# A change to a kernel

A Trainium2 kernel in raw Bass. Each change is traced through the code before it is run; then its result is given, and at the end why.

## The inputs

From the reference program:

~~~python
D_MODEL = 1024
BATCH = 1
SEQ = 128
DEPTH = 1
DEC_BATCH = 1
DEC_SEQ = 1024
PAST_LEN = 128
GRID_W = 64
D_FOURIER = 512
N_FOURIER_GROUPS = 8
FOURIER_GROUP = D_FOURIER // N_FOURIER_GROUPS
D_RWKV = D_MODEL - D_FOURIER
HEAD_SIZE = 64
N_RWKV_HEADS = D_RWKV // HEAD_SIZE
DECAY_LORA = 64
ICLR_LORA = 64
GATE_LORA = 128
D_RWKV_IN = 3 * D_RWKV + 2 * DECAY_LORA + 2 * ICLR_LORA + GATE_LORA
D_IN = D_FOURIER + D_RWKV_IN
D_FF = 2816
N_MOD = 9
RMS_EPS = 1e-6
GN_EPS = 64e-5
kernel_name = 'hybrid_fnet_rwkv7_diffusion_step'
_drawn_inputs = setup_inputs
def setup_inputs(seed: int = 0) -> dict:
    key = jax.random.key(seed)
    ks = jax.random.split(key, 32)
    f32 = jnp.float32
    def nrm(k, shape, s):
        return jax.random.normal(k, shape, f32) * s
    def unif(k, shape, lo, hi):
        return jax.random.uniform(k, shape, f32, lo, hi)
    L = DEPTH
    st_shape = (DEC_BATCH, DEPTH, N_RWKV_HEADS, HEAD_SIZE, HEAD_SIZE)
    return {
        'x_prompt': nrm(ks[0], (BATCH, SEQ, D_MODEL), 1.0),
        'x_sample': nrm(ks[1], (DEC_BATCH, DEC_SEQ, D_MODEL), 1.0),
        'state_fwd': nrm(ks[2], st_shape, 0.5),
        'state_bwd': nrm(ks[3], st_shape, 0.5),
        'c': nrm(ks[4], (DEC_BATCH, D_MODEL), 1.0),
        'c_ctx': nrm(ks[5], (D_MODEL,), 1.0),
        'w_mod': nrm(ks[6], (L, D_MODEL, N_MOD * D_MODEL), 0.5 * D_MODEL ** -0.5),
        'b_mod': nrm(ks[7], (L, N_MOD * D_MODEL), 0.02),
        'norm_g': 1.0 + nrm(ks[8], (L, 3, D_MODEL), 0.05),
        'ffn_w_gate': nrm(ks[9], (L, 2, D_MODEL, D_FF), D_MODEL ** -0.5),
        'ffn_w_up': nrm(ks[10], (L, 2, D_MODEL, D_FF), D_MODEL ** -0.5),
        'ffn_w_down': nrm(ks[11], (L, 2, D_FF, D_MODEL), D_FF ** -0.5),
        'w_in': nrm(ks[12], (L, D_MODEL, D_IN), D_MODEL ** -0.5),
        'shift_mu': unif(ks[13], (L, D_RWKV_IN), 0.2, 0.8),
        'decay_w0': unif(ks[14], (L, 2, D_RWKV), -6.0, -1.0),
        'decay_w2': nrm(ks[15], (L, 2, DECAY_LORA, D_RWKV), 0.5 * DECAY_LORA ** -0.5),
        'iclr_a0': nrm(ks[16], (L, 2, D_RWKV), 0.1),
        'iclr_a2': nrm(ks[17], (L, 2, ICLR_LORA, D_RWKV), 0.5 * ICLR_LORA ** -0.5),
        'gate_g2': nrm(ks[18], (L, GATE_LORA, D_RWKV), GATE_LORA ** -0.5),
        'k_k': 0.85 + nrm(ks[19], (L, D_RWKV), 0.05),
        'k_a': 1.0 + nrm(ks[20], (L, D_RWKV), 0.05),
        'r_k': nrm(ks[21], (L, D_RWKV), 0.1),
        'ln_x_w': 1.0 + nrm(ks[22], (L, D_RWKV), 0.05),
        'ln_x_b': nrm(ks[23], (L, D_RWKV), 0.02),
        'w_out': nrm(ks[24], (L, D_MODEL, D_MODEL), D_MODEL ** -0.5),
        'final_norm': 1.0 + nrm(ks[25], (D_MODEL,), 0.05),
    }
def setup_inputs(seed=0):
    import zlib
    import numpy as np
    out = dict(_drawn_inputs(seed))
    spreads = {}
    factors = {'state_fwd': 8.0, 'state_bwd': 8.0, 'ln_x_w': 8.0, 'ln_x_b': 34.479}
    for name, (base, spread) in spreads.items():
        noise = np.random.default_rng([zlib.crc32(name.encode()), seed]).standard_normal(out[name].shape)
        drawn = base * np.exp(spread * noise) if base else spread * noise
        out[name] = jnp.asarray(drawn.astype(out[name].dtype))
    for name, factor in factors.items():
        out[name] = (out[name] * factor).astype(out[name].dtype)
    return out
~~~

## The kernel

This version passes the check below. Parts that the changes do not touch are left out, as marked.

~~~python
from collections import namedtuple
from contextlib import ExitStack
from itertools import count
import numpy as np
import concourse.bass as bass
from concourse import mybir
ALU = mybir.AluOpType
ACT = mybir.ActivationFunctionType
F32 = mybir.dt.float32
F32R = mybir.dt.float32r
BF16 = mybir.dt.bfloat16
P = 128
D = 1024
KD = D // P
TS = 1024
TP = 128
T = TS + TP
NT = T // P
NC = 3
CW = T // NC
# ... lines 21 to 26 left out
NP = DH // P
HS = 64
NCH = T // HS
SCH = TS // HS
# ... lines 31 to 66 left out
        self.sem, self.names, self.n = sem, list(names), 0
# ... lines 68 to 73 left out
    def wait(self, eng, name):
        eng.wait_ge(self.sem, self.count[name])
# ... lines 76 to 99 left out
def keep_clock(pe, sb, out, columns, n=1):
    for _ in range(n):
        pe.matmul(out[:, 0:columns], sb["cst"][:, C_ID:C_ID + P], sb["cst"][:, 0:columns], start=True, stop=True)
# ... lines 103 to 109 left out
def open_stage(nc, io, sb):
    W = NMOD // 3
    with Stage(nc) as st, nc.psum_tensor("op_ps0", [P, 8, 512], F32) as ps, \
# ... lines 113 to 120 left out
        x_in, w_in = [st.sem(f"x_in{t}") for t in range(NT)], [st.sem(f"w_in{n}") for n in range(W)]
        c_zero = st.sem("c_zero")
        pe_t = Steps(st.sem("pe_s"), ["prm", "bias"] + [f"x{n}" for n in range(2 * NT)] +
                     [f"{name}{j}" for j in range(W) for name in ("sum", "turn")])
        dve_t = Steps(st.sem("dve_s"), ["prm", "bias"] + [f"x{n}" for n in range(0, 2 * NT, 2)] + ["c"] +
                      [name for j in range(W) for name in [f"sum{j}"] + [f"quad{j}_{q}" for q in range(4)] + [f"mod{j}"]] +
                      ["b", "sc", "g", "h"])
# ... lines 128 to 134 left out
        with st.block() as block:
            @block.sync
            def _(sp):
# ... lines 138 to 141 left out
                for j in range(W):
                    sp.dma_start(w[:, j, :, :], wsrc[:, :, j * D:(j + 1) * D]).then_inc(w_in[j], 16)
# ... lines 144 to 171 left out
            def _(pe):
# ... lines 173 to 190 left out
                for j in range(W):
                    pe.wait_ge(w_in[j], 16)
# ... lines 193 to 259 left out
class Modulation:
    COLS, BLOCKS = 768, 8
    def __init__(self, st, io, sb, tmp, ps):
        flat = tmp.rearrange("p a t -> p (a t)")
        self.sb, self.ps, self.w = sb, ps[:, 0:2 * self.COLS // P], flat[:, 0:self.COLS]
        self.acc = flat[:, self.COLS:3 * self.COLS].rearrange("p (s n) -> p s n", s=2)
        self.src = io["w_mod"].rearrange("l (k p) n -> p (l k) n", p=P)
        self.w_in, self.used, self.summed, self.kept = st.sem("mod_in"), st.sem("mod_used"), st.sem("mod_summed"), st.sem("mod_kept")
        self.steps = Steps(st.sem("mod_fix"), ["b", "sc", "g", "h"])
    def load(self, act, g, k):
# ... lines 270 to 273 left out
        act.dma_start(self.w, self.src[:, k, bass.ds(g * self.COLS + (NMOD // 3 * D - self.COLS), self.COLS)]).then_inc(self.w_in, 16)
    def slice(self, dve, g, k, vectors=(0, 1)):
        for s in vectors:
            if s == vectors[0]:
                dve.wait_ge(self.w_in, g * (16 * KD) + (16 * (k + 1) - 16 * KD))
# ... lines 279 to 296 left out
    def keep(self, dve, g):
        dve.wait_ge(self.summed, g - 1)
        n = self.COLS // P
        dve.tensor_scalar(self.sb["mod"][:, bass.ds(g * n + (NMOD // 3 * KD - 2 * n), n), :],
# ... lines 301 to 306 left out
        self.sb, self.order, self.ring, self.acc, self.ps = sb, order, ring, acc, ps
# ... lines 308 to 310 left out
        self.pe_t = Steps(st.sem("stat_pe"), [f"sum{c}" for c in range(NC)])
        self.act_t = Steps(st.sem("stat_act"), [f"sq{c}_{k}" for c, k in order] + ["root"])
        self.dve_t = Steps(st.sem("stat_dve"), [f"acc{c}_{k}" for c, k in rest] + ["mean", "inv"])
# ... lines 314 to 342 left out
class Norm:
    def __init__(self, st, sb, i, h_hi, h_lo, nrm, wide, ps, banks):
        self.sb, self.i, self.h_hi, self.h_lo, self.nrm, self.wide, self.ps, self.banks = sb, i, h_hi, h_lo, nrm, wide, ps, banks
        names = lambda name, c: [f"{name}{c}_{k}" for k in range(KD)]
        self.pe_t = Steps(st.sem("norm_pe"), [f"wide{c}" for c in range(NC)])
        self.act_t = Steps(st.sem("norm_act"), [x for c in range(NC) for x in names("hi", c)])
        self.dve_t = Steps(st.sem("norm_dve"), [f"wide{c}" for c in range(NC)] + [x for c in range(NC) for x in self.chunk(c)])
# ... lines 350 to 358 left out
    def ready(self, eng, c):
# ... lines 360 to 389 left out
    def dve_chunk(self, dve, c, behind={}):
        def lower(k):
            self.act_t.wait(dve, f"hi{c}_{k}")
            for s, a, b in parts(c):
                cols = slice(c * CW + a, c * CW + b)
                last = dve.scalar_tensor_tensor(self.h_lo[:, k, cols], self.temp(c, k)[:, a:b],
                                                self.shift(k, s), self.h_hi[:, k, cols].bitcast(F32), ALU.add, ALU.subtract)
# ... lines 397 to 411 left out
def ffn_stage(nc, io, sb, f, h_hi, h_lo):
# ... lines 413 to 415 left out
    with Stage(nc) as st, nc.psum_tensor(f"ff_ps{f}", [P, 8, 512], F32) as ps, \
# ... lines 417 to 432 left out
        def unit_src(g, u):
            if u in (D0, D1):
                return io["ffn_w_down"][0, f, bass.ds((g * 2 + (u - D0)) * P, P), :]
            src = io["ffn_w_gate"] if u in (G0, G1) else io["ffn_w_up"]
            m = u // 2
            return src[0, f].rearrange("(k p) n -> p k n", p=P)[:, :, bass.ds((g * 2 + m) * P, P)]
        def unit_dst(t, u, slot):
            return t[:, slot, :] if u in (D0, D1) else t[:, slot, :].rearrange("p (k n) -> p k n", k=KD)
        with st.block() as block:
# ... lines 442 to 456 left out
            def _(pe):
                def group(g, first, last_one=False, rest=None):
                    if first:
                        norm.pe(pe)
                    for t in range(TILES):
                        c, m = t // 2, t % 2
                        cols = slice(c * CW, (c + 1) * CW)
                        for which, base, free, done in ((G0, 0, gate_free, gate_done), (U0, 2, up_free, up_done)):
# ... lines 465 to 468 left out
                            for k in range(KD):
# ... lines 470 to 472 left out
                                last = mm3(pe, ps[:, base + t % 2, 0:CW], w_hi[:, u, ks], w_lo[:, u, ks],
                                           h_hi[:, k, cols], h_lo[:, k, cols], k == 0, k == KD - 1)
# ... lines 475 to 477 left out
                    for n in range(DOWNS):
# ... lines 479 to 484 left out
                        for m in range(2):
                            os = slice(o * P, (o + 1) * P)
                            cols = slice(c * CW, (c + 1) * CW)
                            last = mm3(pe, ps[:, 4 + n % DB, 0:CW], w_hi[:, D0 + m, os], w_lo[:, D0 + m, os],
                                       hid_hi[:, m, cols], hid_lo[:, m, cols], m == 0, m == 1)
# ... lines 490 to 560 left out
            def _(dve):
# ... lines 562 to 611 left out
                norm.ready(dve, NC - 1)
# ... lines 613 to 632 left out
def project_stage(nc, io, sb, h_hi, h_lo, zd, u):
    RAW = 2
    with Stage(nc) as st, nc.psum_tensor("pj_ps", [P, 8, 512], F32) as ps, \
# ... lines 636 to 644 left out
        wsrc = io["w_in"][0].rearrange("(k p) n -> p k n", p=P)
# ... lines 646 to 649 left out
        def load(sp, i, slot):
            col = (i + NU) * P if not isinstance(i, int) or i < NZ else (i - NZ) * P
            sp.dma_start(raw[:, slot, :].rearrange("p (k n) -> p k n", k=KD), wsrc[:, :, bass.ds(col, P)])\
              .then_inc(raw_in[slot], 16)
        with st.block() as block:
            @block.sync
            def _(sp):
                def store(i, b):
                    sp.wait_ge(shifted, i + 1)
                    dst = zd[bass.ds(i, 1), :, :].rearrange("a p t -> p (a t)")
                    sp.dma_start(dst, zo[:, b, :]).then_inc(z_out[b], 16)
# ... lines 661 to 678 left out
            def _(pe):
                def chunk(i, b, c, first=False):
                    cols = slice(c * CW, (c + 1) * CW)
# ... lines 682 to 684 left out
                    for k in range(KD):
# ... lines 686 to 688 left out
                        last = mm3(pe, ps[:, 4 * b + c, 0:CW], w_hi[:, b, ks], w_lo[:, b, ks],
                                   h_hi[:, k, cols], h_lo[:, k, cols], k == 0, k == KD - 1)
# ... lines 691 to 737 left out
            def _(dve):
# ... lines 739 to 752 left out
                def z_tile(i, b, stored):
                    m = mu[:, bass.ds(i, 1), :].rearrange("p a j -> p (a j)")
# ... lines 755 to 765 left out
                    for n, (dst, src, j) in enumerate(adds):
                        dve.wait_ge(own, i * ADDS + (n + 1))
                        ins = dve.scalar_tensor_tensor(dst, src, m[:, j:j + 1], dst, ALU.mult, ALU.add)
# ... lines 769 to 788 left out
def fourier_stage(nc, io, sb, u, md, xd, rw, zd, cleared):
    H = TS // 2
    HT = H // P
    with Stage(nc) as st, nc.psum_tensor("fo_ps", [P, 8, 512], F32) as ps, \
# ... lines 793 to 802 left out
        pe_t = Steps(st.sem("pe_s"), ["p0", "p1", "h"] + TOK + ["prompt", "mid"] + [f"{n}{j}" for j in range(NP) for n in "SC"])
        dve_t = Steps(st.sem("dve_s"), ["zero", "first", "e", "o"] + [n for n in TOK if n[0] == "e"] + ["mid"] +
                      [f"{n}{j}" for j in range(NP) for n in ("plus", "minus")])
        act_t = Steps(st.sem("act_s"), ["p0", "p1", "h"] + [n for n in TOK if n[0] == "o"] + ["prompt"] +
                      [f"S{j}" for j in range(NP)])
        with st.block() as block:
            @block.sync
            def _(sp):
# ... lines 811 to 815 left out
                for dst, name in ((rw.w2, "decay_w2"), (rw.a2, "iclr_a2")):
                    sp.dma_start(dst[:, :], io[name][0].rearrange("d i n -> (d i) n")[:, 0:P]).then_inc(weights_in, 16)
# ... lines 818 to 918 left out
def output_stage(nc, io, sb, rw, md, xd):
# ... lines 920 to 926 left out
    with Stage(nc) as st, nc.psum_tensor("op_ps", [P, 8, 512], F32) as ps, \
# ... lines 928 to 937 left out
        dve_t = Steps(st.sem("dve_s"), ["y", "centre", "w0", "w1", "var", "m0", "inv", "wide", "m1", "m2", "norm0", "norm1", "m3",
                                        "norm2", "m4", "bonus", "m5", "gate", "m6", "m7"] +
                      [n for o in range(KD) for n in [f"x{o}_{c}" for c in range(NC)] + [f"w{o + 2}"] * (o + 2 < KD)])
        pe_t = Steps(st.sem("pe_s"), ["mean", "gate", "var", "root0", "root1", "root2"] +
                     [f"o{o}_{c}" for o in range(KD) for c in range(NC)])
        wsrc = io["w_out"][0].rearrange("(k p) n -> p k n", p=P)
        with st.block() as block:
# ... lines 945 to 997 left out
            def _(pe):
                def product(o, c, k):
                    ks, cols = slice(k * P, (k + 1) * P), slice(c * CW, (c + 1) * CW)
                    return mm3(pe, ps[:, (o * NC + c) % 8, 0:CW], w_hi[:, o % 2, ks], w_lo[:, o % 2, ks],
                               m_hi[:, k, cols], m_lo[:, k, cols], k == 0, k == KD - 1)
# ... lines 1003 to 1099 left out
class Rwkv:
    def __init__(self, nc, last):
# ... lines 1102 to 1104 left out
        self.w2, self.a2, self.g2 = kept("w2", [P, P]), kept("a2", [P, P]), kept("g2", [P, P])
# ... lines 1106 to 1110 left out
    def others(self, nc, ctx):
# ... lines 1112 to 1120 left out
        self.bk = sbuf("bk", [P, 2, NCH, 2, HS])
        self.gr = sbuf("gr", [P, 2, 2, NCH, 2 * HS])
        self.bt = sbuf("bt", [P, 2, NCH, P])
        self.sv = sbuf("sv", [P, 2, 2, NCH, HS])
        wt = sbuf("wt", [P, 2, 2, NCH, HS])
        self.pc = sbuf("pc", [P, 2, NCH])
# ... lines 1127 to 1134 left out
def by_chunk(t):
    return t.rearrange("p (c n) -> p c n", c=NCH)
def reverse(t, d):
    return t[:, ::-1] if d else t
def head_sums(pe, sb, ps, x, tiles=range(NT)):
    for t in tiles:
        last = pe.matmul(ps[:, 2 * t:2 * t + 2], x[:, t * P:(t + 1) * P], sb["cst"][:, C_BLK:C_BLK + P:HS],
                         start=True, stop=True)
    return last
def spread(pe, sb, ps, wide, c):
    for t in range(NC):
        last = pe.matmul(ps[:, t * P:(t + 1) * P], wide[:, (c * NC + t) * P:(c * NC + t + 1) * P],
                         sb["cst"][:, C_ID:C_ID + P], start=True, stop=True)
    return last
def widen(eng, wide, inv):
    return eng.tensor_copy(wide.rearrange("p (u n) -> p u n", n=HS), inv[:, :].unsqueeze(2).to_broadcast([P, 2 * NT, HS]))
PP = {n: i for i, n in enumerate(("w0_0", "w0_1", "a0_0", "a0_1", "k_k", "k_a", "r_k", "ln_w", "ln_b", "one_ka"))}
PREP_PE = {0: ("a0_0", ), 1: ("a0_1", ), 2: ("ss_0", "ss_1"), 3: ("ss_2", ), 4: ("a0_2", ), 5: ("w0_0", ), 6: ("w0_1", ),
           7: ("kk_0", ), 8: ("kk_1", ), 9: ("kk_2", ), 10: ("w0_2", ), 11: ("a1_0", ), 12: ("a1_1", ), 13: ("a1_2", ),
           14: ("w1_0", ), 15: ("w1_1", ), 16: ("w1_2", )}
PREP_ACT = {2: ("kda0_0", ), 3: ("kda0_1", ), 4: ("sqrt", ), 6: ("kda0_2", ), 13: ("kda1_0", ), 14: ("kda1_1", ), 15: ("kda1_2", )}
PREP_DVE = {3: (("ss_0", "ss_1"), ("kd0_0", )), 4: (("ss_2", ), ("kd0_1", )), 5: ((), ("inv", )), 6: (("wide", ), ()),
            7: (("kd0_2", ), ("scan0_0", )), 8: (("kk_0", ), ("scan0_1", )), 9: (("kk_1", ), ()), 10: (("kk_2", ), ("ak0_0", )),
            11: (("ak0_1", ), ("scan0_2", )), 12: (("ak0_2", ), ()), 13: (("ak1_0", ), ()), 14: (("kd1_0", ), ("ak1_1", )),
            15: (("kd1_1", ), ("ak1_2", )), 16: (("kd1_2", ), ("scan1_0", )), 17: (("scan1_1", ), ("scan1_2", ))}
class Prep:
    ITEMS = [name for i in sorted(PREP_PE) for name in PREP_PE[i]]
    def __init__(self, st, io, sb, rw, zd, p, ps, weights=True):
        self.weights = weights
        self.io, self.sb, self.rw, self.zd, self.p, self.ps = io, sb, rw, zd, p, ps
        self.z_in, self.w_in = [st.sem(f"z_in{n}") for n in range(3)], [st.sem(f"w_in{n}") for n in range(2)]
        self.pe_t = Steps(st.sem("prep_pe"), self.ITEMS)
        self.act_t = Steps(st.sem("prep_act"), ["kraw", "sq"] + [x for i in range(NCH) for x in self.act_names(i)])
        self.dve_t = Steps(st.sem("prep_dve"), ["pn", "ka1"] + [x for i in range(NCH) for slot in range(2) for x in self.dve_names(i, slot)])
    def items(self, i):
        return list(PREP_PE.get(i, ()))
    def act_names(self, i):
        out = [x for x in self.items(i) if x[0] in "wa"]
        return out + list(PREP_ACT.get(i, ()))
    def dve_names(self, i, slot):
        return list(PREP_DVE.get(i, ((), ()))[slot])
    def of(self, name):
        return (self.act_t if name[0] in "wa" else self.dve_t)
# ... lines 1178 to 1188 stand in the diff
        for name in self.items(i):
            n = self.ITEMS.index(name)
            if n >= 2:
                before = self.ITEMS[n - 2]
                self.of(before).wait(pe, before)
            bank = self.ps[:, n % 2, :]
            if name.startswith("ss"):
                self.act_t.wait(pe, "sq")
                j = int(name[-1])
                last = head_sums(pe, self.sb, bank, rw.sq[:, :], range(j * NC, (j + 1) * NC))
            else:
                c = int(name[-1])
                if name[0] in "wa":
                    d, which = int(name[1]), "wa".index(name[0])
                    rows = slice(HS * d, HS * d + HS)
                    if self.weights:
                        pe.wait_ge(self.w_in[which], 16)
                    last = pe.matmul(bank[:, 0:CW], (rw.w2, rw.a2)[which][rows, :], rw.lora[rows, which, c * CW:(c + 1) * CW],
                                     start=True, stop=True)
                else:
                    self.dve_t.wait(pe, "wide")
                    last = spread(pe, self.sb, bank, rw.sq[:, :], c)
            self.pe_t.did(name, last)
    def act(self, act, i):
        rw, t = self.rw, self.act_t
        if i == 0:
            act.wait_ge(self.z_in[1], 16)
            self.dve_t.wait(act, "ka1")
            t.did("kraw", act.activation(rw.kk[:, :], rw.rkv[:, 1, :], ACT.Identity, scale=self.par("k_k")))
            t.wait(act, "kraw")
            t.did("sq", act.activation(rw.sq[:, :], rw.kk[:, :], ACT.Square))
        for name in self.act_names(i):
            if name == "sqrt":
                self.dve_t.wait(act, "ss_2")
                t.did(name, act.activation(rw.inv[:, :], rw.inv[:, :], ACT.Sqrt))
            elif name.startswith("kda"):
                d, c = int(name[3]), int(name[-1])
                cs = slice(c * NCH // NC, (c + 1) * NCH // NC)
# ... lines 1227 to 1229 left out
            else:
                d, c = int(name[1]), int(name[-1])
                self.pe_t.wait(act, name)
                dst = (rw.sw if name[0] == "w" else rw.ai)[d]
                t.did(name, act.activation(dst[:, c * CW:(c + 1) * CW], self.ps[:, self.ITEMS.index(name) % 2, 0:CW],
                                           ACT.Sigmoid, bias=self.par(f"{name[0]}0_{d}")))
    def dve_head(self, dve):
        at, t = PRM["w0"][0], self.dve_t
        t.did("pn", dve.tensor_copy(
            self.rw.pn[:, 0:9].unsqueeze(2),
            self.sb["prm"][:, at:at + 36].rearrange("p (n f) -> p n f", f=4)[:, :, bass.ds(self.p, 1)]))
        t.wait(dve, "pn")
        t.did("ka1", dve.tensor_scalar(self.par("one_ka"), self.par("k_a"), -1.0, 1.0, ALU.mult, ALU.add))
    def dve(self, dve, i, slot):
        rw, t = self.rw, self.dve_t
        for name in self.dve_names(i, slot):
            kind, c = name.split("_") if "_" in name else (name, "0")
            c, d = int(c), int(kind[-1]) if kind[-1].isdigit() else None
            cols, cs = slice(c * CW, (c + 1) * CW), slice(c * NCH // NC, (c + 1) * NCH // NC)
            if kind == "ss":
                self.pe_t.wait(dve, name)
                six = slice(c * 2 * NC, (c + 1) * 2 * NC)
                ins = dve.tensor_scalar(rw.inv[:, six], self.ps[:, self.ITEMS.index(name) % 2, six], 1e-24, None, ALU.max)
# ... lines 1253 to 1258 left out
            elif kind == "kk":
                self.pe_t.wait(dve, name)
                ins = dve.tensor_tensor(rw.kk[:, cols], self.ps[:, self.ITEMS.index(name) % 2, 0:CW], rw.kk[:, cols], ALU.mult)
            elif kind[:2] == "kd":
                self.act_t.wait(dve, f"kda{d}_{c}")
                ins = dve.tensor_tensor(rw.bk[:, d, cs, 1, :], rw.bk[:, d, cs, 1, :], by_chunk(rw.rkv[:, 1, :])[:, cs], ALU.mult)
            elif kind[:2] == "ak":
                t.wait(dve, f"kk_{c}")
                self.act_t.wait(dve, f"a{d}_{c}")
                ins = dve.tensor_tensor(rw.bk[:, d, cs, 0, :], by_chunk(rw.ai[d])[:, cs], by_chunk(rw.kk[:, :])[:, cs], ALU.mult)
            else:
                self.act_t.wait(dve, f"w{d}_{c}")
                ins = dve.tensor_tensor_scan(reverse(rw.sw[d][:, cols], d), rw.reset[:, 0:CW], reverse(rw.sw[d][:, cols], d), 0.0,
                                             ALU.mult, ALU.add)
            t.did(name, ins)
def diagonal(dram, h):
    step = BI * T + BI
    v = dram[h * HS * T:h * HS * T + HS // BI * step].rearrange("(b q) -> b q", q=step)[:, 0:BI * T]
    return v.rearrange("b (i c n) -> b i c n", i=BI, n=HS)[:, :, :, 0:BI]
Programs = namedtuple("Programs", "powers sync gpsimd tensor vector scalar spe_t sdve_t sact_t prep out_s")
def rw_pair(st, ps, io, sb, rw, zd, md, nd, ud, utd, p, front, ready):
    done, more = front is not None, p + 1 < NP
    GC, NU = 3, 6
    NG, NB, LANES = NCH // GC, NCH // NU, 2 * 2 * NCH
    G1 = 2 * NG
    rows_of = [slice(HS * h, HS * h + HS) for h in range(2)]
    work, ident = rw.work, sb["cst"][:, C_ID:C_ID + P]
    rkv = rw.rkv[:, :, :].rearrange("p n t -> p (n t)")
    raw = [by_chunk(work[:, d * T:(d + 1) * T]) for d in range(2)]
    zs = raw
    lane = lambda n: work[0:LANES, 2 * T + n * 512:2 * T + (n + 1) * 512].rearrange("p (k i j) -> p k i j", k=2, i=BI)
    ni, wi, wit, tmp = (lane(0), lane(1)), (lane(2), lane(3)), (lane(4), lane(5)), lane(6)
    spare = rw.bt[:, 1, :, :].rearrange("p c n -> p (c n)")
    noff = [by_chunk(spare[:, d * T:(d + 1) * T]) for d in range(2)]
    f = [by_chunk(rw.rkv[:, n, :]) for n in range(2)]
    x, xt, r1 = rw.x, rw.xt, rw.xt
    at = rw.bk[:, :, :, 0, :]
    y, yb, rows = rw.y[:, :], work[:, 2 * T:3 * T], rw.kk[:, :]
    cols = lambda t, c: t[:, c * CW:(c + 1) * CW]
# ... lines 1298 to 1304 stand in the diff
    post = lambda k, n: many(k, 0, 0, n) if done else []
    jobs = many("n", 0, 0, NB) + many("n", 1, 0, NB) + many("g", 0, 0, G1) + many("v", 0, 0, NG)
    jobs += [("s", 0, 0)] + many("b", 0, 0, NG) + many("a", 0, 0, NB) + many("z", 0, 0, NB) + post("mean", NC)
    jobs += many("f", 0, 0, NB) + many("g", 1, 0, 2) + many("w", 0, 0, NB) + many("g", 1, 2, 6) + many("q", 0, 0, NB)
    jobs += post("var", 1) + many("g", 1, 6, 10) + many("x", 0, 0, NB) + many("g", 1, 10, G1)
    jobs += many("u", 0, 0, 2 * NB) + post("rstd", NC) + many("f", 1, 0, NB) + many("z", 1, 0, NB) + many("y", 0, 0, NB) + post("gate", NC)
    jobs += many("b", 1, 0, NG) + many("w", 1, 0, NB) + many("a", 1, 0, NB) + many("q", 1, 0, NB) + many("rkk", 0, 0, NC)
    jobs += many("x", 1, 0, NB) + many("u", 1, 0, 2 * NB) + many("y", 1, 0, NB)
    name = lambda k, d, n: f"{k}{d}_{n}"
    on_act = lambda k, d, n: k in ("n", "v", "s", "b", "a", "z", "f", "q", "y") or k == "u" and n % 2 == 0
    on_dve = lambda k, d, n: k in ("n", "g", "w", "x", "mean", "var", "rstd", "gate", "rkk") or k == "u" and n % 2 == 1
    names = lambda k, d, a, b: [name(*job) for job in many(k, d, a, b)]
    inv_of = lambda d, a, b: [f"{k}{d}_{r}" for r in range(a, b) for k in ("times", "minus")]
    share = [0, 1, 2, 3, 5]
    act_of = lambda k, d: [name(*job) for job in jobs if job[:2] == (k, d) and on_act(*job)]
    odd = lambda d: [name("u", d, n) for n in range(1, 2 * NB, 2)]
    dve_names = ["pc0", "first0", "A0", "B0", "pc1", "first1", "A1", "B1", "K0", "R0"] + ["y"] * done
    dve_names += names("n", 0, 0, NB) + names("n", 1, 0, NB) + names("g", 0, 0, 8)
    for n in range(4):
        dve_names += inv_of(0, share[n], share[n + 1]) + [name("g", 0, 8 + n)]
    dve_names += inv_of(0, share[4], BI - 1) + ["t0"] + inv_of(1, 0, BI - 1) + ["t1", "K1", "R1"]
    dve_names += names("mean", 0, 0, NC * done) + names("g", 1, 0, 2) + names("w", 0, 0, NB) + names("g", 1, 2, 6)
    dve_names += names("var", 0, 0, done) + names("g", 1, 6, 10) + names("x", 0, 0, NB) + names("g", 1, 10, G1)
    dve_names += ["inv", "wide"] * done + ["rk0"] + odd(0) + names("rstd", 0, 0, NC * done) + names("bonus", 0, 0, NC * done)
    dve_names += names("gate", 0, 0, NC * done) + names("w", 1, 0, NB) + ["rk1"] + names("rkk", 0, 0, NC) + names("x", 1, 0, NB) + odd(1)
    dve_names += ["pp"]
    act_names = ["P0", "iP0", "P1", "iP1"] + act_of("n", 0) + act_of("n", 1) + act_of("v", 0) + act_of("s", 0) + act_of("b", 0)
    act_names += act_of("a", 0) + act_of("z", 0) + act_of("f", 0) + names("sq", 0, 0, NC * done) + act_of("q", 0) + ["sqrt"] * done
    act_names += act_of("u", 0) + act_of("f", 1) + act_of("z", 1) + names("affine", 0, 0, NC * done) + act_of("y", 0)
    act_names += act_of("b", 1) + act_of("a", 1) + act_of("q", 1) + act_of("u", 1) + act_of("y", 1)
    pe_t = Steps(st.sem("pe_s"), [name(*job) for job in jobs])
    dve_t = Steps(st.sem("dve_s"), dve_names)
    act_t = Steps(st.sem("act_s"), act_names)
    pool_t = Steps(st.sem("pool_s"), ["zero", "one"])
    n_out, n_in, u_out, u_in, t_out, t_in = ([st.sem(f"{n}{d}") for d in range(2)]
                                             for n in ("n_out", "n_in", "u_out", "u_in", "t_out", "t_in"))
    y_out, s_in, g_in, out_s = st.sem("y_out"), st.sem("s_in"), st.sem("g_in"), st.sem("out_s")
    bank = {job: n % 8 for n, job in enumerate(jobs)}
    spe_t = Steps(st.sem("spe_s"), [x for i in range(NCH) for x in (f"S{i}_0", f"S{i}_1", *[f"Y{i - 1}"] * (i > 0), f"M{i}",
                                                              *["st"] * (i == NPC + 1))] + [f"Y{NCH - 1}"])
    sdve_t = Steps(st.sem("sdve_s"), ["zero"] + [x for i in range(NCH) for x in
                                                 [f"S{i}_0", f"S{i}_1"] + [f"M{i}_0", f"M{i}_1"]])
    sact_t = Steps(st.sem("sact_s"), [x for i in range(NCH) for x in [f"Y{i}"] + ["st"] * (i == NPC)])
    spool_t = Steps(st.sem("spool_s"), [f"mp{i}_{d}" for i, d in SD])
    prep = Prep(st, io, sb, rw, zd, p + 1, ps[:, 6:8, :]) if more else None
    def copied(eng, k, d, n):
        if on_act(k, d, n):
            act_t.wait(eng, name(k, d, n))
        if on_dve(k, d, n):
            dve_t.wait(eng, name(k, d, n))
    def sync(sp):
        flat = lambda t, d: t[d][0:P * T].rearrange("(p t) -> p t", t=T)
        lanes = lambda t, h, b: t[(2 * h + b // 2) * NCH:(2 * h + b // 2 + 1) * NCH, b % 2]
        blocks = lambda t, h, b: diagonal(t, h)[b].rearrange("i c j -> c i j")
        HB = [(h, b) for h in range(2) for b in range(HS // BI)]
        def there(d):
            act_t.wait(sp, name("n", d, NB - 1))
            sp.dma_start(flat(nd, d), work[:, d * T:(d + 1) * T]).then_inc(n_out[d], 16)
            sp.wait_ge(n_out[d], 16)
            dve_t.wait(sp, "y" if done else "R0")
            for h, b in HB:
                sp.dma_start(lanes(ni[d], h, b), blocks(nd[d], h, b)).then_inc(n_in[d], 16)
        def back(d):
            dve_t.wait(sp, f"minus{d}_{BI - 2}")
            for h, b in HB:
                sp.dma_start(blocks(ud[d], h, b), lanes(wi[d], h, b)).then_inc(u_out[d], 16)
            dve_t.wait(sp, f"t{d}")
            for h, b in HB:
                sp.dma_start(blocks(utd[d], h, b), lanes(wit[d], h, b)).then_inc(t_out[d], 16)
            act_t.wait(sp, "iP1")
            sp.wait_ge(t_out[d], 16 * len(HB))
            sp.dma_start(xt[d].rearrange("p c n -> p (c n)"), flat(utd, d)).then_inc(t_in[d], 16)
            sp.wait_ge(u_out[d], 16 * len(HB))
            sp.dma_start(x[d].rearrange("p c n -> p (c n)"), flat(ud, d)).then_inc(u_in[d], 16)
        for d, key in enumerate(("state_fwd", "state_bwd")):
            sp.dma_start(rw.st[:, d, :], io[key][0, 0, bass.ds(p * 2, 2), :, :].rearrange("h v k -> (h v) k"))\
              .then_inc(s_in, 16)
        there(0)
# ... lines 1383 to 1388 stand in the diff
        if done:
            dve_t.wait(sp, name("gate", 0, NC - 1))
            sp.dma_start(md[bass.ds(p + (NP - 1), 1), :, :].rearrange("a p t -> p (a t)"), y).then_inc(y_out, 16)
        if more:
            pe_t.wait(sp, name("x", 1, NB - 1))
            dve_t.wait(sp, name("rkk", 0, NC - 1))
            prep.sync(sp)
            for sem in prep.z_in + prep.w_in:
                sp.wait_ge(sem, 16)
        sact_t.wait(sp, "st")
        for d, key in enumerate(("state_f", "state_b")):
            sp.dma_start(io[key][0, 0, bass.ds(p * 2, 2), :, :].rearrange("h v k -> (h v) k"), rw.m0[:, d, :])\
              .then_inc(out_s, 16)
        for d in range(2):
            sp.wait_ge(t_in[d], 16)
            sp.wait_ge(u_in[d], 16)
        sp.wait_ge(s_in, 32)
        sp.wait_ge(g_in, 16)
        if done:
            sp.wait_ge(y_out, 16)
        sp.wait_ge(out_s, 32)
    def gpsimd(pool):
        both = work[0:LANES, 2 * T + 1024:2 * T + 2048]
        dve_t.wait(pool, "y" if done else "R0")
        pool_t.did("zero", pool.memset(both, 0.0))
        pool_t.wait(pool, "zero")
        pool_t.did("one", pool.memset(both.rearrange("p (k i) -> p k i", i=BI * BI)[:, :, ::BI + 1], 1.0))
        if done:
            dve_t.wait(pool, "inv")
            dve_t.wait(pool, "wide")
        for i, d in SD:
            c = order[d][i]
            if i:
                sdve_t.wait(pool, f"M{i - 1}_{d}")
            else:
                sdve_t.wait(pool, "zero")
            spool_t.did(f"mp{i}_{d}", pool.tensor_scalar(rw.mp[:, d, :], old(i, d), rw.pc[:, d, c:c + 1], None, ALU.mult))
    def tensor(pe):
        def heads(out, q, w, v):
            for j in range(NU):
                for h in range(2):
                    last = pe.matmul(out[rows_of[h], j * HS:(j + 1) * HS], w(rows_of[h], h, q * NU + j),
                                     v(rows_of[h], h, q * NU + j), start=True, stop=True)
            return last
        def pair(k, d, q, count, one):
            for j in range(count):
                for h in range(2):
                    ins = one(ps[:, bank[k, d, 2 * q + h], :], rows_of[h], h, q * count + j, j)
                    if j == count - 1:
                        pe_t.did(name(k, d, 2 * q + h), ins)
        if done:
            front.sact_t.wait(pe, f"Y{NCH - 1}")
            front.sdve_t.wait(pe, f"M{NCH - 1}_1")
        else:
            for sem in ready.z_in:
                pe.wait_ge(sem, 16)
        ready.act_t.wait(pe, f"w1_{NC - 1}")
        for n, (k, d, q) in enumerate(jobs):
            if n >= 8:
                copied(pe, *jobs[n - 8])
            out = ps[:, n % 8, :]
            if k in ("g", "u") and q % 2 == 0:
                continue
            if k == "g":
                if q == 1:
                    dve_t.wait(pe, f"R{d}")
                pair(k, d, q // 2, GC, lambda out, rows, h, c, j: pe.matmul(
                    out[:, j * P:(j + 1) * P], rw.bk[rows, d, c, :, :].rearrange("p b n -> p (b n)"),
                    rw.ar[rows, d, :, c * HS:(c + 1) * HS], start=True, stop=True))
                continue
            if k == "u":
                copied(pe, "x", d, q // 2)
                copied(pe, "z", d, q // 2)
                pair(k, d, q // 2, NU, lambda out, rows, h, c, j: pe.matmul(
                    out[0:HS, j * HS:(j + 1) * HS], x[d][rows, c, :], zs[d][rows, c, :], start=True, stop=True))
                continue
            if k == "n":
                if q == 0:
                    dve_t.wait(pe, f"B{d}")
                last = heads(out, q, lambda rows, h, c: rw.bk[rows, d, c, 0, :],
                             lambda rows, h, c: rw.ar[rows, d, 0, c * HS:(c + 1) * HS])
            elif k in ("b", "v"):
                if k == "b" and d and q == 0:
                    pe_t.wait(pe, name("f", 1, NB - 1))
                for j in range(GC):
                    c = q * GC + j
                    src = rw.bk[:, d, c, :, :].rearrange("p b n -> p (b n)") if k == "b" else \
                        rkv[:, 2 * T + (c - 1) * HS:2 * T + (c + 1) * HS]
                    last = pe.transpose(out[:, j * P:(j + 1) * P], src, ident)
            elif k == "s":
                pe.wait_ge(s_in, 32)
                for h in range(2):
                    for dd in range(2):
                        last = pe.matmul(out[rows_of[h], dd * HS:(dd + 1) * HS], rw.st[rows_of[h], dd, :],
                                         ident[rows_of[h], rows_of[h]], start=True, stop=True)
# ... lines 1484 to 1512 left out
            elif k in ("mean", "rkk"):
                dve_t.wait(pe, "y" if k == "mean" else "rk1")
                for x_ in (y, ) if k == "mean" else (rw.sq, rw.kk):
                    last = pe.matmul(out[:, 0:CW], sb["cst"][:, C_BLK:C_BLK + P], cols(x_, q),
# ... lines 1517 to 1523 left out
            else:
                last = pe.matmul(out[:, 0:CW], rw.g2[:, :], cols(rw.lora[:, 2, :], q), start=True, stop=True)
# ... lines 1526 to 1533 left out
                                 old(i, d)[rows_of[h]], start=True, stop=True)
            spe_t.did(f"S{i}_{d}", last)
        def m_part(i, d):
            c = order[d][i]
            sdve_t.wait(pe, f"S{i}_{d}")
            for h in range(2):
                last = pe.matmul(ps[rows_of[h], 4, d * HS:(d + 1) * HS], rw.bt[:, d, c, HS * h:HS * h + HS],
                                 rw.sv[:, d, h, c, :], start=True, stop=True)
            if d:
                spe_t.did(f"M{i}", last)
        def y_part(i):
            if i:
                sact_t.wait(pe, "st" if i == NPC + 1 else f"Y{i - 1}")
            out = lambda d, h: ps[rows_of[h], 5, d * HS:(d + 1) * HS]
            for d in range(2):
                c = order[d][i]
                for h in range(2):
                    pe.matmul(out(d, h), old(i, d)[rows_of[h]], rw.ar[rows_of[h], d, 1, c * HS:(c + 1) * HS],
                              start=d == 0, stop=False)
            for d in range(2):
                c = order[d][i]
                for h in range(2):
                    last = pe.matmul(out(d, h), rw.sv[:, d, h, c, :], rw.gr[:, d, h, c, HS:2 * HS], start=False, stop=d == 1)
            spe_t.did(f"Y{i}", last)
        for i in range(NCH):
            for d in range(2):
                s_part(i, d)
            if i:
                y_part(i - 1)
            else:
                keep_clock(pe, sb, ps[:, 4, P:3 * P], 2 * P, 2)
            for d in range(2):
                m_part(i, d)
            if i == NPC + 1:
                sact_t.wait(pe, f"Y{NPC}")
                for h in range(2):
                    for d in range(2):
# ... lines 1571 to 1580 stand in the diff
        out = ps[:, bank[k, d, q], 0:GC * P]
        six = out.rearrange("p (c n) -> p c n", c=NU)
        cs = slice(q * NU, (q + 1) * NU)
        if k == "n":
            last = copy(raw[d][:, cs, :], six)
        elif k == "b":
            last = copy(rw.bt[:, d, q * GC:(q + 1) * GC, :], out.rearrange("p (c n) -> p c n", c=GC))
        elif k == "v":
            src = out[HS:P].rearrange("p (c h n) -> p h c n", c=GC, h=2)
            for dd in range(2):
                for h in range(2):
                    last = copy(rw.sv[HS:P, dd, h, q * GC:(q + 1) * GC, :], src[:, h])
        elif k == "a":
            last = copy(at[:, d, cs, :], six)
        elif k == "s":
            if done:
                eng.wait_ge(front.out_s, 32)
            for h in range(2):
                last = copy(rw.m0[rows_of[h], :, :], out[rows_of[h], 0:P].rearrange("p (d n) -> p d n", d=2))
        elif k == "z":
            if q == 0:
                eng.wait_ge(n_out[d], 16)
            last = copy(zs[d][:, cs, :], six)
        elif k == "f":
            if d == 0 and q == 0:
                dve_t.wait(eng, "R1")
            last = copy(f[d][:, cs, :], six)
        elif k == "q":
            last = copy(r1[d][:, cs, :], six)
        elif k == "u":
            last = neg(rw.gr[0:HS, d, q % 2, q // 2 * NU:(q // 2 + 1) * NU, 0:HS], six[0:HS])
        else:
            last = neg(rw.ar[:, d, 0, q * NU * HS:(q + 1) * NU * HS], out)
        tr.did(name(k, d, q), last)
    def vector(dve):
        did = dve_t.did
        def ends(d):
# ... lines 1618 to 1648 left out
                    dve.wait_ge(n_in[d], 16 * 8)
                    pool_t.wait(dve, "one")
                    if d:
                        dve_t.wait(dve, f"minus0_{BI - 2}")
                else:
                    dve_t.wait(dve, f"minus{d}_{r - 1}")
                j = r if d else BI - 1 - r
                rows, cs = (slice(j + 1, BI), slice(0, j + 1)) if d else (slice(0, j), slice(j, BI))
                shape = [LANES, 2, rows.stop - rows.start, cs.stop - cs.start]
                t = tmp[:, :, rows, cs]
                did(f"times{d}_{r}", dve.tensor_tensor(t, ni[d][:, :, rows, j:j + 1].to_broadcast(shape),
                                                       wi[d][:, :, j:j + 1, cs].to_broadcast(shape), ALU.mult))
                dve_t.wait(dve, f"times{d}_{r}")
                did(f"minus{d}_{r}", dve.tensor_tensor(wi[d][:, :, rows, cs], wi[d][:, :, rows, cs], t, ALU.subtract))
        def turn(d):
            dve_t.wait(dve, f"minus{d}_{BI - 2}")
            did(f"t{d}", dve.tensor_copy(wit[d], wi[d].rearrange("p k i j -> p k j i")))
        def product(k, d):
            for q in range(NB):
                pe_t.wait(dve, name(k, d, q))
                xs = x[d][:, q * NU:(q + 1) * NU, :]
                did(name(k, d, q), dve.tensor_tensor(
                    xs, xs, ps[:, bank[k, d, q], 0:NU * HS].rearrange("p (c n) -> p c n", c=NU),
                    ALU.subtract if k == "w" else ALU.add))
        def out_of(k, c):
            pe_t.wait(dve, name(k, 0, c))
            return ps[:, bank[k, 0, c], 0:CW]
        def both(d):
            if d == 1 and done:
                pe_t.wait(dve, name("rstd", 0, NC - 1))
            dve_t.wait(dve, f"R{d}")
            did(f"rk{d}", dve.scalar_tensor_tensor(by_chunk((rw.sq, rw.kk)[d][:, :]), by_chunk(rw.ar[:, d, 1, :]),
                                                   rw.pn[:, PP["r_k"]:PP["r_k"] + 1], rw.bk[:, d, :, 1, :],
                                                   ALU.mult, ALU.mult))
        def inner(d):
            for q in range(1, 2 * NB, 2):
                finish(dve, dve_t, "u", d, q, dve.tensor_copy, lambda o, i: dve.tensor_scalar(o, i, -1.0, None, ALU.mult))
        if done:
            front.spe_t.wait(dve, f"Y{NCH - 1}")
            front.sdve_t.wait(dve, f"M{NCH - 1}_1")
        else:
            for sem in ready.z_in:
                dve.wait_ge(sem, 16)
            ready.dve_t.wait(dve, f"scan1_{NC - 1}")
        for d in range(2):
            ends(d)
            read(d)
            write(d, 0)
        write(0, 1)
        receive(0)
        if done:
            front.sact_t.wait(dve, f"Y{NCH - 1}")
            did("y", dve.tensor_tensor(y, y, yb, ALU.add))
        for d in range(2):
            outside(d)
        for n in range(8):
            masked(0, n)
        for n in range(4):
            invert(0, share[n], share[n + 1])
            masked(0, 8 + n)
        invert(0, share[4], BI - 1)
        turn(0)
        invert(1, 0, BI - 1)
        turn(1)
        write(1, 1)
        receive(1)
        if done:
            for c in range(NC):
                did(name("mean", 0, c), dve.scalar_tensor_tensor(cols(y, c), out_of("mean", c), -1.0 / HS, cols(y, c),
                                                                 ALU.mult, ALU.add))
        for n in range(0, 2):
            masked(1, n)
        product("w", 0)
        for n in range(2, 6):
            masked(1, n)
        if done:
            pe_t.wait(dve, name("var", 0, 0))
            did(name("var", 0, 0), dve.tensor_scalar(norm_inv, ps[:, bank["var", 0, 0], 0:2 * NT], 1.0 / HS, GN_EPS,
                                                     ALU.mult, ALU.add))
        for n in range(6, 10):
            masked(1, n)
        product("x", 0)
        for n in range(10, G1):
# ... lines 1732 to 1739 left out
        if done:
            for c in range(NC):
                did(name("rstd", 0, c), dve.tensor_tensor(cols(y, c), out_of("rstd", c), cols(y, c), ALU.mult))
            for c in range(NC):
                act_t.wait(dve, name("affine", 0, c))
                did(name("bonus", 0, c), dve.tensor_tensor(cols(y, c), cols(y, c), cols(rw.bonus, c), ALU.add))
            for c in range(NC):
                dve_t.wait(dve, name("bonus", 0, c))
                did(name("gate", 0, c), dve.tensor_tensor(cols(y, c), out_of("gate", c), cols(y, c), ALU.mult))
        product("w", 1)
        both(1)
        for c in range(NC):
            did(name("rkk", 0, c), dve.tensor_tensor(cols(rw.bonus, c), out_of("rkk", c), cols(rw.rkv[:, 2, :], c), ALU.mult))
# ... lines 1753 to 1758 left out
        if more:
            dve_t.wait(dve, "pp")
            prep.dve_head(dve)
        for i in range(NCH):
# ... lines 1763 to 1767 left out
            if more:
                prep.dve(dve, i, 0)
            for d in range(2):
                c = order[d][i]
                new = rw.st[:, d, :] if i == NPC - 1 else rw.m[:, (i + 1) % 2, d, :]
# ... lines 1773 to 1776 left out
            if more:
                prep.dve(dve, i, 1)
    def powers(act, d):
        ready.dve_t.wait(act, f"scan{d}_{NC - 1}")
        act_t.did(f"P{d}", act.activation(rw.e1[d], rw.sw[d], ACT.Exp, scale=-DECAY))
        act_t.did(f"iP{d}", act.activation(rw.e2[d], rw.sw[d], ACT.Exp, scale=DECAY))
    def scalar(act, behind):
# ... lines 1784 to 1799 left out
        if done:
            for c in range(NC):
                dve_t.wait(act, name("mean", 0, c))
                act_t.did(name("sq", 0, c), act.activation(cols(rows, c), cols(y, c), ACT.Square))
# ... lines 1804 to 1810 left out
        if done:
            for c in range(NC):
                dve_t.wait(act, name("rstd", 0, c))
                act_t.did(name("affine", 0, c), act.activation(cols(y, c), cols(y, c), ACT.Identity, bias=par("ln_b"),
# ... lines 1815 to 1823 left out
        if more:
            prep.act(act, 0)
        for i in range(NCH):
# ... lines 1827 to 1831 left out
            if i == NPC:
# ... lines 1833 to 1836 left out
            if more and i + 1 < NCH:
                prep.act(act, i + 1)
                if i + 1 == NCH - 1:
                    behind.powers(act, 0)
    return Programs(powers, sync, gpsimd, tensor, vector, scalar, spe_t, sdve_t, sact_t, prep, out_s)
def rw_pairs(nc, io, sb, rw, zd, md, nd, ud, utd):
    with Stage(nc) as st, nc.psum_tensor(fresh("g_ps"), [P, 8, 512], F32) as ps:
        pairs = [None]
        st.tag = "_first"
        first, ones = Prep(st, io, sb, rw, zd, 0, ps[:, 6:8, :], weights=False), st.sem("ones")
        for p in range(NP):
            st.tag = f"_{p}"
            pairs.append(rw_pair(st, ps, io, sb, rw, zd, md, nd, ud, utd, p, pairs[-1], pairs[-1].prep if p else first))
        with st.block() as block:
# ... lines 1851 to 1860 left out
            def _(pe):
                for i in range(NCH):
# ... lines 1863 to 1866 left out
            def _(dve):
# ... lines 1868 to 1872 left out
                for i in range(NCH):
# ... lines 1874 to 1878 left out
            def _(act):
                for i in range(NCH):
# ... lines 1881 to 1887 left out
        rw = Rwkv(nc, last)
        fourier_stage(nc, io, sb, u, md, xd, rw, zd, cleared)
    return rw
def out_stage(nc, io, sb):
    RING = 8
    with Stage(nc) as st, nc.psum_tensor("ou_ps", [P, RING, 512], F32) as ps, \
# ... lines 1894 to 1897 left out
        with st.block() as block:
# ... lines 1899 to 1929 left out
            def _(sp):
                for t in range(NT):
                    sp.wait_ge(copied[0], t + 1)
                    sp.wait_ge(copied[1], t + 1)
                    dst = io["y_sample"][0, t * P:(t + 1) * P, :] if t * P < TS else io["y_prompt"][0, :, :]
                    sp.dma_start(dst, rows[:, t, :]).then_inc(stored, 16)
                sp.wait_ge(stored, 16 * NT)
def program(nc, io, upto=99):
    with ExitStack() as ctx:
        def keep(name, shape, dt=F32):
            return ctx.enter_context(nc.sbuf_tensor(name, shape, dt))
        sb = {"cst": keep("cst", [P, NCST]), "prm": keep("prm", [P, NPRM]), "mod": keep("mod", [P, NMOD * KD, 2]),
              "bmod": keep("bmod", [P, NMOD * KD]), "inv": keep("inv", [P, NT]), "cs": keep("cs", [P, KD, 2])}
        zd = nc.dram_tensor("z_dram", [NZ, P, T], F32).ap()
# ... lines 1944 to 1966 left out
def kernel(**inputs):
# ... lines 1968 to 1970 left out
    arrays = {name: np.ascontiguousarray(a) for name, a in inputs.items()}
    for name, a in zip(("consts", "feat", "dft_s", "dft_p", "alternate"), constants()):
        arrays[name] = np.ascontiguousarray(a)
    io = {name: nc.dram_tensor(name, a.shape, mybir.dt.from_np(a.dtype), kind="ExternalInput").ap()
          for name, a in arrays.items()}
    for name, shape in OUTPUTS:
        io[name] = nc.dram_tensor(name, shape, F32, kind="ExternalOutput").ap()
# ... lines 1978 to 1980 left out
~~~

## The check

Each version is built for the chip and then run in the instruction-level simulator with its race detector on. The run must end, and the outputs must be finite and agree with the reference within bounds. A version can fail by a data race, a semaphore race, a deadlock, NaN or inf, wrong values, a read of memory that it has not written, or a refusal by the build. The simulator fills memory that was never written with NaN and refuses most reads of bytes that still belong to an earlier tile.

## Change 1, to the kernel above

~~~diff
--- before.py
+++ after.py
@@ -1178,11 +1178,13 @@
     def par(self, name):
         return self.rw.pn[:, PP[name]:PP[name] + 1]
     def sync(self, sp):
-        rw, cols = self.rw, bass.ds(self.p * P, P)
+        rw = self.rw
         for n in (1, 0, 2):
             sp.dma_start(rw.rkv[:, n, :], self.zd[bass.ds(self.p + NP * n, 1), :, :].rearrange("a p t -> p (a t)"))\
               .then_inc(self.z_in[n], 16)
-        for dst, name, sem in ((rw.w2, "decay_w2", self.w_in[0]), (rw.a2, "iclr_a2", self.w_in[1])) * self.weights:
+    def sync_weights(self, sp):
+        cols = bass.ds(self.p * P, P)
+        for dst, name, sem in ((self.rw.w2, "decay_w2", self.w_in[0]), (self.rw.a2, "iclr_a2", self.w_in[1])):
             sp.dma_start(dst[:, :], self.io[name][0].rearrange("d i n -> (d i) n")[:, cols]).then_inc(sem, 16)
     def pe(self, pe, i):
         rw = self.rw
@@ -1298,7 +1300,7 @@
     norm_inv = rw.mp[:, 0, 0:2 * NT]
     par = lambda n: rw.pp[:, PP[n]:PP[n] + 1]
     order = [list(range(SCH, NCH)) + list(range(SCH)), list(range(NCH - 1, SCH - 1, -1)) + list(range(SCH - 1, -1, -1))]
-    NPC = NCH - SCH
+    NPC, OPENING = NCH - SCH, 5
     SD = [(i, d) for i in range(NCH) for d in range(2)]
     old = lambda i, d: rw.m0[:, d, :] if i == NPC else rw.m[:, i % 2, d, :]
     many = lambda k, d, a, b: [(k, d, q) for q in range(a, b)]
@@ -1383,6 +1385,9 @@
         there(1)
         back(0)
         back(1)
+        if more:
+            ready.pe_t.wait(sp, Prep.ITEMS[-1])
+            prep.sync_weights(sp)
         if done:
             pe_t.wait(sp, name("gate", 0, NC - 1))
         sp.dma_start(rw.g2[:, :], io["gate_g2"][0][:, bass.ds(p * P, P)]).then_inc(g_in, 16)
@@ -1571,10 +1576,10 @@
                         last = pe.matmul(ps[rows_of[h], 5, 2 * P + d * HS:2 * P + (d + 1) * HS], rw.st[rows_of[h], d, :],
                                          ident[rows_of[h], rows_of[h]], start=True, stop=True)
                 spe_t.did("st", last)
-            if more and prep.items(i):
+            if i < OPENING or not (more and prep.items(i)):
+                keep_clock(pe, sb, ps[:, 0, P:3 * P], 2 * P)
+            if more:
                 prep.pe(pe, i)
-            else:
-                keep_clock(pe, sb, ps[:, 0, P:3 * P], 2 * P)
         y_part(NCH - 1)
     def finish(eng, tr, k, d, q, copy, neg):
         pe_t.wait(eng, name(k, d, q))
~~~

### Trace

1. Hunks in order.
 - Hunk 1: `Prep.sync` keeps the three `z_in` loads. The loads of `rw.w2`/`rw.a2` (semaphores `w_in[0]`, `w_in[1]`) move to `sync_weights`.
 - Hunk 2: adds `OPENING = 5`.
 - Hunk 3: after `back(1)`, under `more`, sp waits for `Prep.ITEMS[-1]` on `ready.pe_t`, then calls `sync_weights`.
 - Hunk 4: `keep_clock` into bank 0, columns 128..383, now also runs for i < 5 when `more`. `prep.pe` is called on every trip when `more`.

2. Hunk 1: who calls `sync`? Pair p calls `prep.sync(sp)`, whose prep has `weights=True`. `first` has `weights=False`, where `(...) * self.weights` made an empty tuple, so its `sync` loads the same as before. Its w2/a2 come from `fourier_stage`, by `sp.dma_start(dst[:, :], io[name][0]...[:, 0:P])`. `sync_weights` takes `cols = bass.ds(self.p * P, P)` with `self.p` = p + 1, the same columns and shape [128,128] as before. All names resolve: `self.rw`, `self.io`, `self.w_in`.

3. Can the moved write overtake a reader of the old weights? The visible readers are the matmuls `(rw.w2, rw.a2)[which][rows, :]` in `Prep.pe`. In pair p the old weights belong to `ready`: `first` for p = 0, and the previous pair's prep after that. `ITEMS` is built over `sorted(PREP_PE)`, so its last entry comes from trip 16: `("w1_2", )`. The a2 readers (a0_0 to a1_2) all precede it, the last being a1_2 at trip 13. TensorE matmuls complete in program order, as the Trainium skill states, so the increment after w1_2 covers every earlier read. `self.pe_t.did(self.name...)` puts the increment on the matmul itself (`self.pe_t.did(name, last)`). The write-after-read is ordered by `ready.pe_t.wait(sp, Prep.ITEMS[-1])`.

4. Is the new write ordered after the previous write of the same bytes? For p ≥ 1, the previous pair's sp ran `for sem in prep.z_in + prep.w_in: sp.wait_ge(sem, 16)` before going on, and the PE waited on `w_in[which]` too. For p = 0, the fourier load's wait is in left-out lines; `first`'s matmuls already needed it, and the new write follows them.

5. The new data's readers: `pe.wait_ge(self.w_in[which], 16)` precedes each matmul of the new prep. One DMA increments each of the two semaphores by 16, so 16 means landed; no other DMA shares them. The pair's tag (`st.tag = f"_{p}"`) separates them between pairs, and the sp's final waits on `w_in` still stand in the `more` block.

6. Could the removed position have carried a wait that matters? The old loads followed `pe_t.wait(sp, name("x", 1, NB - 1))` and the rkk wait. Those protect `rw.rkv` (f overwrites it, x and rkk read it), and the z loads still stand behind them. w2 and a2 are tensors of their own (`kept("w2", [P, P])`), with no printed view of another buffer over them.

7. Deadlock from the new sp wait? For p = 0, `first.pe` runs for all NCH = 1152/64 = 18 trips before the pair's PE program. For p ≥ 1, the producer is the previous pair's PE loop at i = 16. `back(1)` has just waited for this pair's `t1` on DVE, whose vector program begins with `front.spe_t.wait(dve, f"Y{NCH - 1}")`, or for p = 0 with the `scan1_2` wait. So w1_2 is already past; sp cannot be stuck there.

8. Hunk 4, control flow. Without `more`, `i < OPENING or not (False)` is always true: unchanged. With `more`, i = 0..4 has keep_clock then prep items; i = 5..16 only items; i = 17 has no items, so keep_clock, and `prep.pe` runs an empty loop. `prep` is not touched when it is None.

9. Bank 0 inside the scan. Which engine could access it while keep_clock writes? The printed scan uses bank 4 for M, 5 for Y and st, and Prep has `ps[:, 6:8, :]`. The bank of S stands in left-out lines. If it is bank 0, `m_part` for d = 0 and 1 has done `sdve_t.wait(pe, f"S{i}_{d}")` before keep_clock, so the S reads are over, and S of the next trip comes later on the PE. The last pair already writes here on every trip. The bits that `start=True` clears matter only for an open group; Y is the one that accumulates, in bank 5, and its four-plus-four matmuls are closed before.

10. What does bank 0 hold at i = 0? NB = 3, G1 = 12, NG = 6. With `done` the jobs count 116 against 106 without (mean 3, var 1, rstd 3, gate 3). The last pair has 116: index 112, u1_5, is the last in bank 0. Pairs with both `done` and `more` have the same list, hence the same owner and the same order as the last pair's existing keep_clock at i = 0.

11. Pair 0 is new: `done` false, `more` true, 106 jobs. Check of the sum: 6 + 12 + 6 + 1 + 6 + 3 + 3 + 3 = 40; to g1_11 61; u0 67; f1, z1, y0 76; b1, w1, a1, q1 91; rkk 94; x1 97; u1 103; y1 106. Index 104 is in bank 0: y1_1, read by ScalarE through `last = neg(rw.ar[:, d, 0, ...], out)`. No later job reuses the bank, so the job loop's `copied` never waits for it. A TensorE write beside that read would be a collision. Is the read over by i = 0's keep_clock?

12. S of trip 0, d = 1 takes chunk `order[1][0]` = 17. Its operands other than `old(i, d)` are not printed. y1 writes `rw.ar[:, 1, 0, :]`, and no job after it reads that half, while Y reads only `rw.ar[.., d, 1, ..]`. The scan's S matmul is thus its only evident consumer, and chunk 17 is written by y1_2 (chunks 12..17). A PE wait for y1_2 is therefore needed by data before `s_part(0, 1)`. `act_names` ends with `act_of("y", 1)`, so that count includes y1_1, and the keep_clock comes after S and M of the trip. The wait line itself is left out; the data dependence makes it the likely one.

13. Neighbours: `prep.pe` follows keep_clock on the PE, in banks 6 and 7 with the same waits as before. `keep_clock` reads only `sb["cst"]`, writes 256 fp32 columns within one 2 KiB bank (bytes 512 to 1535), and no printed line reads those columns.

14. Weighing. The weights move has its read-before-write closed by the `w1_2` wait and its use by `w_in`. The riskiest new access is pair 0's first keep_clock into bank 0, where y1_1 stood; it rests on the scan's need for y1_2, plus `m_part`'s `sdve_t.wait(pe, f"S{i}_{d}")` for S. No fault follows from the printed lines, so the forecast is that the version passes, with some doubt left for the unseen wait.

Verdict before the run: it passes the check (chance of passing: 87 in 100).

### Result

The version failed with a data race.

~~~text
RaceCondition: Single-core race (core 0)
READ(rw_rkv) without proper synchronization with prior op WRITE(rw_rkv) that updates z_in0_0 to 16, but this READ only waited on z_in0_0 >= 0. The prior op is SDMA packets on HWDGE queue of SP (qSPDynamicHW) engines 0,1,2,3,4,5,6,7,8,9,10,11,12,13,14,15 (#192 on engine 0).
Prior Instruction I-6328 :  SP DMACopy out=[dt.float32@rw_rkv_set:[[3456, 128], [1, 1152]]] in=[dt.float32@z_dram_set+147456:[[1152, 128], [1, 1152]]] queue=qSPDynamicHW mode=Copy oob_is_err=True cce_op=AluOpType.bypass single_packet=False ant_dge_precooked=True  update:S[z_in0_0]+=16
Current Instruction I-13313 : DVE TensorTensor out=[dt.float32@rw_ar_set+1152:[[4608, 128], [1, 1152]]] in=[dt.float32@rw_rkv_set:[[3456, 128], [1, 1152]], dt.float32@rw_work_set+3456:[[6144, 128], [1, 1152]]] op=AluOpType.mult  update:S[dve_s_1]++1
~~~

## Trying a fix

The DVE multiply on `dve_s_1` in pair 1 reads `rkv[:, 0, :]`, written by the load on `z_in0_0` from pair 0's `prep`. With `done`, `vector` and `tensor` wait for `front` but for no `ready.z_in`; only `prep.act` waits, on `z_in[1]`, the first load. Before the change, `w2` and `a2` were loaded behind all three z loads on SP's queue. Each engine's strongly ordered increment made the PE's `w_in` wait cover the z writes, and `front.spe_t` passed this to DVE. `sync_weights` now issues them ahead of the z loads, so that cover is gone. `z_in[2]`, read by `v` on the PE and `rkk` on DVE, lost it as well. Waiting for all three counts at the start of both compute programs, whether or not `done` holds, keeps the early weights.

~~~diff
--- before.py
+++ after.py
@@ -1445,7 +1445,6 @@
             front.sact_t.wait(pe, f"Y{NCH - 1}")
             front.sdve_t.wait(pe, f"M{NCH - 1}_1")
-        else:
-            for sem in ready.z_in:
-                pe.wait_ge(sem, 16)
+        for sem in ready.z_in:
+            pe.wait_ge(sem, 16)
         ready.act_t.wait(pe, f"w1_{NC - 1}")
         for n, (k, d, q) in enumerate(jobs):
@@ -1693,7 +1692,7 @@
             front.sdve_t.wait(dve, f"M{NCH - 1}_1")
         else:
-            for sem in ready.z_in:
-                dve.wait_ge(sem, 16)
             ready.dve_t.wait(dve, f"scan1_{NC - 1}")
+        for sem in ready.z_in:
+            dve.wait_ge(sem, 16)
         for d in range(2):
             ends(d)
~~~

Each semaphore in `ready.z_in` receives one increment of 16, so DVE and the PE now see all three loads complete before a pair reads `rkv`. SP issues those loads in the previous pair after `x1` and `rkk`, both earlier than the new waits, so no circular wait arises. The remaining doubt is another access, in a left-out line, that also leaned on the old order behind `w_in`; the stores and the `g2` load appear to be covered otherwise. Chance of passing: 88 in 100.

The patched version passed the check.

The run confirms that the added waits clear the race; it was not run on a chip. They cure the fault and keep the early weights. The statement "only `prep.act` waits" is false, since sp waits on all of `prep.z_in` too. `rkk` lost the cover through `w_in` but kept another: `invert` waits for `n_in`, issued after those sp waits. The PE wait was not tested alone and looks spare: its "v" jobs follow `dve_t.wait(pe, f"R{d}")`.

## Why change 1 failed

A semaphore proves another load's landing only where its increments are ordered behind that load's writes. The Trainium skill's DMA page gives the rule: each engine's semaphore write is strongly ordered behind that engine's earlier writes, and both loads span 128 partitions, so 16 engines. Before the change the PE's `w_in` waits covered the z loads, and the waits on `pe_t` and `act_t` in pair 0's `prep.dve` carried this to DVE as well. On a chip stale reads are permitted too; the scan probably hides the load's latency (not run).

The trace in hindsight. Step 6 failed. It asked which waits stood in front of the old loads, answered that they "protect `rw.rkv`", and stopped. It never asked what those loads' own completion had proved to others. Step 5 likewise took "`pe.wait_ge(self.w_in[which], 16)` precedes each matmul" as concerning only w2/a2.

The printed code pointed to it. In `Prep`, the printed lines wait for `z_in[1]` alone, in `act`, and in `vector` the waits on `ready.z_in` are in the `else`.

Step 7 quoted that very `front.spe_t.wait(dve, ...)` line, only for deadlock. Step 3 misquotes `self.pe_t.did(name, last)`. Step 13's "no printed line reads those columns" can hold for the scan only: `finish` reads columns 0 to 383 of bank 0 for y1_1, as step 11 itself implies. The job counts 106 and 116, and the bank-0 owners, recount correctly. The riskiest access named in step 14, bank 0, was not what failed, and that step's "No fault follows from the printed lines" overlooked that no printed wait still covered `z_in[0]` for DVE's first reads in pair 1.

To carry over. When a DMA is moved ahead of others on its queue, list every consumer of the others' data and check that each still has a wait covering it; a wait on the moved DMA's semaphore may have been the only one.
